# A change to a kernel

A Trainium2 kernel in raw Bass. Each change is traced through the code before it is run; then its result is given, and at the end why.

## The inputs

From the reference program:

~~~python
D_MODEL = 1024
BATCH = 1
SEQ = 256
DEPTH = 2
DEC_BATCH = 8
DEC_SEQ = 4
PAST_LEN = 256
PAGE_SIZE = 128
HEAD_DIM = 64
N_HEADS_A = 8
N_KV_A = 2
N_IDX_HEADS = 4
D_IDX = 64
IDX_TOPK_MAX = 256
N_HEADS_B = 8
N_KV_B = 2
MOBA_BLOCK = 256
MOBA_TOPK_MAX = 3
N_GROUPS = 4
EXPERTS_PER_GROUP = 8
N_EXPERTS = N_GROUPS * EXPERTS_PER_GROUP
D_EXPERT = 256
TOPK_IN_GROUP = 2
MOE_ROW_BLOCK = 128
ROPE_THETA = 10000.0
RMS_EPS = 1e-6
Q_BLOCK_DSA = 128
Q_BLOCK_MOBA = 32
WIDTH_A = N_HEADS_A * HEAD_DIM
KV_WIDTH_A = N_KV_A * HEAD_DIM
WIDTH_B = N_HEADS_B * HEAD_DIM
KV_WIDTH_B = N_KV_B * HEAD_DIM
IN_SPLITS = (WIDTH_A, KV_WIDTH_A, KV_WIDTH_A, N_IDX_HEADS * D_IDX, D_IDX, N_IDX_HEADS,
             WIDTH_B, KV_WIDTH_B, KV_WIDTH_B, D_MODEL, D_MODEL)
D_IN = sum(IN_SPLITS)
kernel_name = 'dsa_moba_hier_moe_decoder_step'
~~~

The reference program's inputs, by name, type and shape:

~~~text
x_prompt: float32 [1, 256, 1024]
x_sample: float32 [8, 4, 1024]
c_prompt: float32 [1, 1024]
c_sample: float32 [8, 1024]
cache_k_a: float32 [2, 20, 128, 2, 64]
cache_v_a: float32 [2, 20, 128, 2, 64]
cache_idx_k: float32 [2, 20, 128, 64]
cache_k_b: float32 [2, 20, 128, 2, 64]
cache_v_b: float32 [2, 20, 128, 2, 64]
page_table: int32 [8, 2]
w_ada: float32 [2, 1024, 6144]
b_ada: float32 [2, 6144]
g_mix: float32 [2, 1024]
w_in: float32 [2, 1024, 3908]
w_proj_a: float32 [2, 512, 1024]
w_proj_b: float32 [2, 512, 1024]
w_out: float32 [2, 1024, 1024]
g_ffn: float32 [2, 1024]
w_router_group: float32 [2, 1024, 4]
b_router_group: float32 [2, 4]
w_router_expert: float32 [2, 1024, 32]
b_router_expert: float32 [2, 32]
w_exp_gate: float32 [2, 32, 1024, 256]
w_exp_up: float32 [2, 32, 1024, 256]
w_exp_down: float32 [2, 32, 256, 1024]
g_final: float32 [1024]
~~~

## The kernel

This version passes the check below. Parts that the changes do not touch are left out, as marked.

~~~python
from contextlib import ExitStack
import concourse.bass as bass
import numpy as np
from concourse import mybir
F32 = mybir.dt.float32
I32 = mybir.dt.int32
ALU = mybir.AluOpType
ACT = mybir.ActivationFunctionType
AX = mybir.AxisListType.X
D = 1024
DEPTH = 2
NP, NB, TS = 256, 8, 4
NS = NB * TS
T = NP + NS
PAGE, PAGES, POOL = 128, 2, 20
PAST = PAGE * PAGES
HD = 64
NH, NKV, GQ = 8, 2, 4
NIDX = 4
N_EXP, D_EXP, N_GRP = 32, 256, 4
KEEP_P, KEEP_S = 64, 65
EPS = 1e-6
SCALE = HD ** -0.5
OFF = -1.0e30
KD = D // 128
NCOND = 1 + NB
NMOD = 6 * KD
SH1, SC1, GT1, SH2, SC2, GT2 = (i * KD for i in range(6))
PAIR = 2048
RING = 12
PAIRS = 144
ROUNDS = PAIRS // RING
P_MOD0 = 0
P_QI, P_KW, P_KAB, P_V, P_QA, P_QB, P_GATE = 8, 9, 10, 11, 12, 14, 16
P_MOD1, P_MOD2 = 24, 32
P_PROJ, P_OUT, P_EXP = 40, 44, 48
SLOTS = 2 * T
BLK = 32
MAXBLK = T // BLK
SLOTP = SLOTS + BLK
SB = [(i * 128, min(128, SLOTS - i * 128)) for i in range((SLOTS + 127) // 128)]
C_ID, C_ONE, C_LOW, C_SUM, C_ROW = (i * 128 for i in range(5))
C_ROT = C_ONE
C_HEAD = 640
C_COS = C_HEAD + 4
C_SIN = C_COS + T
C_CB1 = C_SIN + T
C_CB0 = C_CB1 + 128
C_SM = C_CB1 + 256
C_REV = C_SM + T
C_END = C_REV + T
S_WR = 0
S_GM = S_WR + KD * 36
S_GF = S_GM + KD
S_BA = S_GF + KD
S_BR = S_BA + NMOD
S_END = S_BR + 36
CHUNKS = ["qi0", "qi1", "ki", "ka", "kb"] + [f"qa{i}" for i in range(4)] + [f"qb{i}" for i in range(4)]
UNITS = [("b", 0, 0), ("b", 0, 1), ("b", 1, 0), ("b", 1, 1), ("b", 2, 0),
         ("a", 0, 0), ("a", 0, 1), ("a", 1, 0), ("a", 1, 1), ("a", 2, 0)]
def turned(u):
    return 1 if UNITS[u][1] == 0 else 2
BETWEEN = [[f"g{n}"] for n in range(16)] + [["mod1"], ["mt1"], ["mod2"], [], ["mt2"], []]
GATHERS = [(k, hf) for hf in range(2) for k in range(KD)]
FAR = 4
NEXT_EARLY = 2
# ... lines 67 to 92 left out
PLAN = [(l, name) for l in range(DEPTH) for name in plan(l)]
NBANK = 4
def stream(l):
    dense = [(l, pair) for pair in range(P_QI, P_EXP)]
    if l == 0:
        dense = [(l, P_MOD0 + k) for k in range(KD)] + dense
    if l + 1 < DEPTH:
        dense += [(l + 1, P_MOD0 + k) for k in range(KD)]
    return dense + [(l, P_EXP + j) for j in range(3 * N_EXP) if j not in APART]
EXTRA = 8
ROUND = RING // 3
LATE = 1 + 4 * ROUND
TAIL = LATE + 3
APART = range(3 * LATE, 3 * LATE + EXTRA)
STREAM = [entry for l in range(DEPTH) for entry in stream(l)]
AT = {entry: i for i, entry in enumerate(STREAM)}
SOFT = [5 if u[1] == 2 else 7 for u in UNITS]
EXPS = [2 if u[1] == 2 else 4 for u in UNITS]
IX = 68
R_HOT, R_GAP, R_SEL0, R_SEL, R_WTS, ROUTE = 23, 24, 38, 45, 60, 64
def soft_end(u):
    return sum(SOFT[:u + 1])
class Banks:
    def __init__(self, full, drained, psum):
        self.full, self.drained, self.psum = full, drained, psum
        self.place = {job: (i % NBANK, i // NBANK) for i, job in enumerate(PLAN)}
    def ap(self, l, name):
        return self.psum[self.place[l, name][0]][:, :]
    def wait_free(self, eng, l, name):
        b, i = self.place[l, name]
        eng.wait_ge(self.drained[b], i + 1)
    def wait_full(self, eng, l, name):
        b, i = self.place[l, name]
        eng.wait_ge(self.full[b], i + 1)
    def wait_drained(self, eng, l, name):
        b, i = self.place[l, name]
        eng.wait_ge(self.drained[b], i + 2)
    def filled(self, ins, l, name):
        ins.then_inc(self.full[self.place[l, name][0]], 1)
    def done(self, ins, l, name):
        ins.then_inc(self.drained[self.place[l, name][0]], 1)
class Signal:
    def __init__(self, sem, per, ahead=0):
        self.sem, self.ahead, self.n, self.l = sem, ahead, 0, 0
        self.per = per if isinstance(per, tuple) else (per,) * DEPTH
    def begin(self, l):
        assert l == 0 or self.n == self.per[l - 1], (self.sem.name, self.n)
        self.l, self.n = l, 0
    def up(self, ins):
        self.n += 1
        assert self.n <= self.per[self.l], (self.sem.name, self.n)
        ins.then_inc(self.sem, 1)
    def wait(self, eng, l, n=None):
        n = self.per[l] if n is None else n
        eng.wait_ge(self.sem, sum(self.per[:l]) + n + self.ahead)
    def wait_so_far(self, eng, l):
        assert l == self.l
        self.wait(eng, l, self.n)
def begin(l, *signals):
    for signal in signals:
        signal.begin(l)
def bc(ap, shape):
    return ap.to_broadcast(shape)
def decoder_trunk(nc, wstream, small, consts, pages, page_table, x_in, c_in, gfin,
                  y_out, ka_out, kb_out, ki_out, vp_out, vs_out):
    with ExitStack() as ctx:
        def sb(name, shape, dt=F32):
            return ctx.enter_context(nc.sbuf_tensor(name, shape, dt))
        def sem(name):
            return ctx.enter_context(nc.semaphore(name))
# ... lines 163 to 185 left out
        fold = sb("fold", [128, 32])
# ... lines 187 to 189 left out
        def carve(at, *shape):
            n = int(np.prod(shape))
            a = work[:, at:at + n]
            if len(shape) == 2:
                return a.rearrange("p (a b) -> p a b", b=shape[1])
            if len(shape) == 3:
                return a.rearrange("p (a b c) -> p a b c", b=shape[1], c=shape[2])
            return a
# ... lines 198 to 200 left out
        q.update(ki=ki[:, :], ka=ka[:, :], kb=kb[:, :])
# ... lines 202 to 231 left out
        gu = mraw[:, :]
# ... lines 233 to 240 left out
        P = [ctx.enter_context(nc.psum_tensor(f"ps{i}", [128, 512], F32)) for i in range(8)]
        pgu, pgut, py, pzs = P[4:]
# ... lines 243 to 263 left out
        gu_done, gu_kept, gut_done = sem("gu_done"), sem("gu_kept"), sem("gut_done")
        silu_done, hdn_ready = sem("silu_done"), sem("hdn_ready")
# ... lines 266 to 308 left out
        def within(at):
            return nc.s_assert_within(at, 0, SLOTS, skip_runtime_bounds_check_because="blocks start inside the expert's slots")
# ... lines 311 to 314 left out
        def hold(eng, count):
            eng.reg_alu(count, count, 0, ALU.max)
        def diag(t, rows0, rows, at=0, width=16):
            base = t[rows0:rows0 + rows, 0, at:at + 1]
            return bass.AP(base.tensor, base.offset, [list(base.ap[0]), [64, NB // 2], [48, 2], [1, width]])
        def unit_keys(u):
            return [128, 256, T][UNITS[u][1]]
        def by_seq(ap, n):
            return ap.rearrange("p k (b t) -> p k b t", t=TS)
# ... lines 324 to 328 left out
            def load_pages(of, w0, n, s):
                for b in range(NB):
                    for p in range(PAGES):
                        page = sp.value_load(ptab[0:1, b * PAGES + p:b * PAGES + p + 1], min_val=0, max_val=POOL - 1)
                        src = pages[bass.ds(page + of * POOL, 1), :, w0 * 128:(w0 + n) * 128]
                        sp.dma_start(pg[:, b, 0:n, p * PAGE:(p + 1) * PAGE],
                                     src.rearrange("o p (n k) -> p (o n) k", n=n)).then_inc(s, 16)
            def load_extra(of, j):
                sp.dma_start(extra[j], wstream[of * PAIRS + P_EXP + APART[j]]).then_inc(extra_w[j], 16)
# ... lines 338 to 367 left out
        def _(g):
# ... lines 369 to 375 left out
            for i in range(1, 4):
                part = within_slots[i * BLK:(i + 1) * BLK, :]
                nc.gpsimd.tensor_scalar(part, part, -1.0 * i * BLK, None, ALU.add).then_inc(slots_made, 1)
                g.wait_ge(slots_made, i + 1)
            g.sem_inc(cosed.sem, 1)
            g.wait_ge(zeroed, 4)
            def step(signal, ins):
                signal.up(ins)
                signal.wait_so_far(g, l)
# ... lines 385 to 390 left out
            for l in range(DEPTH):
# ... lines 392 to 429 left out
                with g.Fori(0, N_EXP) as e:
                    first = g.value_load(table[0:1, 0, bass.ds(e, 1)], min_val=0, max_val=SLOTS)
                    nblk = g.value_load(table[0:1, 1, bass.ds(e, 1)], min_val=1, max_val=MAXBLK)
                    with g.Fori(0, nblk) as b:
                        n = g.snap(seen, min_val=0, max_val=200)
                        at = within(first + b * BLK)
                        g.wait_ge(gu_done, n + 1)
                        nc.gpsimd.tensor_copy(xs[:, :, :], xsort[:, :, bass.ds(at, BLK)]).then_inc(x_staged, 1)
                        g.wait_ge(x_staged, n + 1)
                        g.reg_add(seen, seen, 1)
        @block.tensor
        def _(pe):
# ... lines 442 to 451 left out
            def add_square(k):
                return mm(pgu[:, 0:T], ones, h[:, k, :], start=(k == 0), stop=(k == KD - 1))
# ... lines 454 to 461 left out
            for l in range(DEPTH):
                begin(l, ss, shift, logits, counted, next_done, far)
                def weights(pair, of=l):
                    i = AT[of, pair]
                    pe.wait_ge(w_in[i % RING], 16 * (i // RING + 1))
                    return ring[:, i % RING, :]
                def job(name):
                    assert PLAN[len(issued)] == (l, name), (PLAN[len(issued)], name)
                    issued.append(name)
                    banks.wait_free(pe, l, name)
                    return banks.ap(l, name)
                def dense(out, w, rhs, stride=128, k0=0, n=KD):
                    for k in range(n):
                        last = mm(out, w[:, (k0 + k) * stride:(k0 + k) * stride + 128], rhs(k),
                                  start=(k == 0), stop=(k == n - 1))
                    return last
                used_up = []
                def keep_warm(n):
                    for _ in range(n):
                        mm(pzs[:, :], ident, cs[:, 0:512], start=True, stop=True, skip_group_check=True)
                def free_after(name):
                    used_up.append(name)
                def free_used():
                    while used_up:
                        banks.wait_full(pe, l, used_up.pop(0))
                        pe.sem_inc(w_free, 1)
                def filled(ins, name):
                    banks.filled(ins, l, name)
                    free_used()
                def squares(m, n0):
                    if m:
                        sq.wait(pe, l, n0 + m)
                        last = add_square(m - 1)
                        if m == KD:
                            ss.up(last)
                def modulation(r, of, name):
                    ps = job(name)
                    for k in range(KD):
                        w = weights((P_MOD0, P_MOD1, P_MOD2)[r] + k, of)
                        for c in range(4):
                            last = mm(ps[32 * c:32 * c + 32, :], sc[:, k, :], w[:, c * 512:(c + 1) * 512],
                                      start=(k == 0), stop=(k == KD - 1), skip_group_check=True)
                        if k < KD - 1:
                            last.then_inc(w_free, 1)
                    filled(last, name)
                    free_after(name)
                def next_modulation(part):
                    for k in part:
                        w = weights(P_MOD0 + k, l + 1)
                        for c in range(4):
                            last = mm(pzs[32 * c:32 * c + 32, :], sc[:, k, :], w[:, c * 512:(c + 1) * 512],
                                      start=(k == 0), stop=(k == KD - 1), skip_group_check=True)
                        if k < KD - 1:
                            last.then_inc(w_free, 1)
                        else:
                            next_done.up(last)
                            next_done.wait(pe, l)
                            pe.sem_inc(w_free, 1)
                def turn_modulation(raw, name):
                    ps = job(name)
                    if raw == "next":
                        next_kept.wait(pe, l)
                    else:
                        banks.wait_drained(pe, l, raw)
                    for j in range(4):
                        last = nc.tensor.transpose(ps[:, j * 128:(j + 1) * 128], mraw[:, j * 128:(j + 1) * 128], ident)
                    filled(last, name)
# ... lines 529 to 531 left out
                def project(c, w, t):
                    ps = job(f"p.{c}")
                    for k in range(KD):
                        if c == "qi0" and l:
                            normed.wait(pe, l, k + 1)
                        elif c == "qi0" and k % 2:
                            norm1.wait(pe, l, 4 + (k + 1) // 2)
                        elif c == "qi0":
                            normed.wait(pe, l, k // 2 + 1)
                        last = mm(ps[:, 0:T], w[:, t * 1024 + k * 128:t * 1024 + (k + 1) * 128], h[:, k, :],
                                  start=(k == 0), stop=(k == KD - 1))
                    filled(last, f"p.{c}")
                def sample_scores(ps, qp, new_keys, part, p0, n):
                    hold(pe, seen)
                    for new in (True, False):
                        for odd in range(2):
                            for c in range(4):
                                b = 2 * c + odd
                                rhs = new_keys[p0:p0 + n, NP:T] if new else pg[p0:p0 + n, b, part, :]
                                last = mm(ps[32 * c:32 * c + 32, PAST:T] if new else ps[32 * c:32 * c + 32, 0:PAST],
                                          qp[p0:p0 + n, b, :], rhs, start=(odd == 0), stop=(odd == 1), skip_group_check=True)
                    return last
# ... lines 554 to 612 left out
                for i, c in enumerate(CHUNKS[5:]):
# ... lines 614 to 616 left out
                    if i == 0:
                        ps = job("v2")
                        banks.wait_drained(pe, l, "vt")
                        filled(mm(ps[0:NS, 0:256], fold[:, :], vparts, start=True, stop=True), "v2")
                    if i % 2:
                        free_after(f"p.{c}")
# ... lines 623 to 724 left out
                for m in range(KD):
# ... lines 726 to 730 left out
                    w = weights(P_PROJ + m // 2)[:, (m % 2) * 1024:(m % 2) * 1024 + 1024]
                    for half, c in enumerate("ab"):
                        ps = job(f"y{c}{m}")
                        if m == 0 and half == 0:
                            banks.wait_drained(pe, l, f"o{len(UNITS) - 1}")
                        last = dense(ps[:, 0:T], w, lambda k: yT[:, 4 * half + k, :], k0=4 * half, n=4)
                        filled(last, f"y{c}{m}")
                    if m % 2:
                        free_after(f"yb{m}")
                def route_logits(k):
                    xgain.wait(pe, l, 2 * (k + 1))
                    for tb in range(3):
                        last = mm(py[:, tb * 36:(tb + 1) * 36], hs4[:, k, :] if tb == 2 else h[:, k, tb * 128:(tb + 1) * 128],
                                  sm[:, l, S_WR + k * 36:S_WR + (k + 1) * 36], start=(k == 0 and tb == 0), stop=(k == KD - 1),
                                  skip_group_check=True)
                    if k == KD - 1:
                        logits.up(last)
# ... lines 748 to 758 left out
                def square_sums(of, first):
                    for tb in range(2):
                        mm(pgut[:, tb:tb + 1], of[:, tb * 128:(tb + 1) * 128], ones[:, 0:1], start=(first and tb == 0), stop=not first,
                           skip_group_check=True)
                    for c in range(4):
                        last = mm(pgut[32 * c:32 * c + 32, 2:3], of[:, NP:T], ones[:, 0:1], start=False, stop=not first,
                                  skip_group_check=True)
                    return last
# ... lines 767 to 794 left out
                route.wait(pe, l, R_HOT)
                mm(pgut[:, 96:160], ones, hot[:, 0:2, :], start=True, stop=True)
                counted.up(mm(pgut[:, 160:192], ones[0:NS, :], hot[0:NS, 2, :], start=True, stop=True))
                mm(ps[:, 0:64], cs[:, C_LOW:C_LOW + 128], hot[:, 0:2, :], start=True, stop=False, skip_group_check=True)
                mm(ps[:, 64:96], seqs[NS:2 * NS, :], hot[NS:2 * NS, 2, :],
# ... lines 800 to 809 left out
                def gather(hf, k0):
                    part = slice(hf * T, (hf + 1) * T)
                    outs = []
                    for c in range(4):
# ... lines 814 to 818 left out
                    for tb in range(2):
                        if k0 == 0:
                            route.wait(pe, l, (R_SEL0, R_SEL)[hf] - 4 + 2 * tb)
                        for c in range(4):
                            mm(outs[c][:, 0:T], hrow[:, tb, (k0 + c) * 128:(k0 + c + 1) * 128], sel[:, tb, part],
                               start=(tb == 0), stop=False, skip_group_check=True)
                    if k0 == 0:
                        route.wait(pe, l, (R_SEL0, R_SEL)[hf])
                    for c in range(4):
                        last = mm(outs[c][:, 0:T], hrow_s[32 * c:32 * c + 32, k0 // 4 * 128:k0 // 4 * 128 + 128],
                                  sel[32 * c:32 * c + 32, 2, part], start=False, stop=True, skip_group_check=True)
                        if k0:
                            filled(last, f"x{k0 + c}.{hf}")
# ... lines 832 to 851 left out
                for k in range(KD):
# ... lines 853 to 855 left out
                    c = k % 4
                    last = mm(pgu[32 * c:32 * c + 32, :], xsort[:, k, 0:BLK], ws[k // 4][:, c * 512:(c + 1) * 512],
                              start=(k < 4), stop=(k >= 4), skip_group_check=True)
                last.then_inc(gu_done, 1)
                route.wait(pe, l)
                zbanks = [banks.psum[b] for b in range(NBANK)] + [pzs]
                def clear():
                    for k in range(FAR, KD):
                        banks.wait_drained(pe, l, f"x{k}.1")
                    for z in zbanks:
                        last = mm(z[:, :], bc(zero[:, 0:1], [1, 128]), bc(zero[:, 0:1], [1, 512]), start=True, stop=False, skip_group_check=True)
                    last.then_inc(cleared, 1)
                    pe.wait_ge(cleared, l + 1)
                def expert_weight(e, i, rounds=0):
                    j = 3 * e + i
                    if j in APART:
                        pe.wait_ge(extra_w[APART.index(j)], 16 * (l + 1))
                        return extra[APART.index(j)]
                    at = AT[l, P_EXP + j]
                    pe.wait_ge(w_in[at % RING], rounds * 16 + 16 * (at // RING + 1))
                    return ring[:, at % RING, :]
                def combine(n, last_one=False):
                    pe.wait_ge(y_kept, n + 1)
                    pe.wait_ge(comb_ready, n + 1)
                    for i in range(2):
                        for c in range(4):
                            mm(zbanks[c][:, i * NP:(i + 1) * NP], yb[32 * c:32 * c + 32, i * 128:(i + 1) * 128],
                               comb[32 * c:32 * c + 32, 0:NP], start=False, stop=last_one, skip_group_check=True)
                    for c in range(4):
                        last = mm(pzs[32 * c:32 * c + 32, 0:256], comb[32 * c:32 * c + 32, NP:T], yb[32 * c:32 * c + 32, :],
                                  start=False, stop=last_one, skip_group_check=True)
                    last.then_inc(combined, 1)
                def down(n, e, rounds=0):
                    w = expert_weight(e, 2, rounds)
                    pe.wait_ge(hdn_ready, n + 1)
                    for f in range(2):
                        for c in range(4):
                            last = mm(py[32 * c:32 * c + 32, 0:256], hdn[:, f, :], w[:, f * D + c * 256:f * D + (c + 1) * 256],
                                      start=(f == 0), stop=(f == 1), skip_group_check=True)
                    last.then_inc(y_done, 1)
                def up(ws):
                    n = pe.snap(seen, min_val=0, max_val=200)
                    pe.wait_ge(x_staged, n + 1)
                    for k in range(KD):
                        c = k % 4
                        last = mm(pgu[32 * c:32 * c + 32, :], xs[:, k, :], ws[k // 4][:, c * 512:(c + 1) * 512],
                                  start=(k < 4), stop=(k >= 4), skip_group_check=True)
                    last.then_inc(gu_done, 1)
                    return n
                def turn(n):
                    pe.wait_ge(gu_kept, n + 1)
                    for i in range(4):
                        last = mm(pgut[:, i * BLK:(i + 1) * BLK], gu[:, i * 128:(i + 1) * 128], fold[:, :], start=True, stop=True)
                    last.then_inc(gut_done, 1)
                def turn_and_combine(n):
                    turn(n)
                    combine(n)
                    pe.reg_add(seen, seen, 1)
                def look_ahead(next_blocks):
                    pe.reg_mov(blocks, blocks_ahead)
                    pe.reg_mov(blocks_ahead, pe.value_load(next_blocks, min_val=1, max_val=MAXBLK))
                    return pe.snap(blocks, min_val=1, max_val=MAXBLK)
                def first_expert(next_blocks):
                    hold(pe, seen)
                    ws = [expert_weight(0, i) for i in range(2)]
                    more = look_ahead(next_blocks)
                    clear()
                    turn(pe.snap(seen, min_val=0, max_val=200))
                    pe.sem_inc(combined, 1)
                    pe.reg_add(seen, seen, 1)
                    with pe.If(more > 1):
                        with pe.Fori(1, more) as b:
                            n = up(ws)
                            down(n, 0)
                            turn_and_combine(n)
                    pe.wait_ge(gu_done, pe.snap(seen, min_val=0, max_val=200) + 1)
                    pe.sem_inc(w_free, 2)
                def expert(e, next_blocks, rounds=0):
                    ws = [expert_weight(e, i, rounds) for i in range(2)]
                    hold(pe, seen)
                    n = up(ws)
                    more = look_ahead(next_blocks)
                    down(n, e - 1, rounds)
                    with pe.If(more > 1):
                        with pe.Fori(1, more) as b:
                            turn_and_combine(pe.snap(seen, min_val=0, max_val=200))
                            down(up(ws), e, rounds)
# ... lines 943 to 964 left out
                for i in range(2):
                    last = nc.tensor.transpose(pgut[:, i * 128:(i + 1) * 128], gu[:, i * 128:(i + 1) * 128], ident)
                last.then_inc(zs_turned, 1)
                for m in range(KD):
                    sq.wait(pe, l, KD + m + 1)
                    mm(pgu[:, 0:NP], ones, squared[:, m, 0:NP], start=(m == 0), stop=(m == KD - 1))
                sqs.wait(pe, l)
                for m in range(KD):
                    last = mm(pgu[:, NP:T], ones, squared[:, m, NP:T], start=(m == 0), stop=(m == KD - 1))
                ss.up(last)
                if l + 1 < DEPTH:
# ... lines 976 to 978 left out
        def _(a):
            act = nc.scalar.activation
            a.dma_start(gf[:, :], gfin).then_inc(extra_in, 16)
            a.dma_start(ptab[:, :], page_table).then_inc(extra_in, 16)
            a.wait_ge(zeroed, 4)
            a.wait_ge(cond_in, 16)
            act(sc[:, :, :], sc[:, :, :], ACT.Silu).then_inc(silu_c, 1)
            a.wait_ge(start_in, 16 * 2)
            for k in range(KD):
                act(h[:, k, :], x[:, k, :], ACT.Square).then_inc(sq.sem, 1)
            seen = a.alloc_register("act_blocks")
            a.reg_mov(seen, 0)
            for l in range(DEPTH):
                def copy_out(name, out, src):
                    banks.wait_full(a, l, name)
                    banks.done(act(out, src, ACT.Copy), l, name)
                def square_root(which, ap):
                    mean.wait(a, l, which + 1)
                    root.up(act(ap, ap, ACT.Sqrt))
                def between(names):
                    for name in names:
                        if name[0] == "g":
                            banks.wait_full(a, l, name)
                            banks.done(act(gate[:, int(name[1:]), :], banks.ap(l, name)[:, 0:T], ACT.Sigmoid), l, name)
                        elif name[:3] == "mod":
                            copy_out(name, mraw[:, :], banks.ap(l, name))
                begin(l, root, exps, rexp, sq, normed, sqs, shift_kept, next_kept, far_kept, shift_rows)
                square_root(0, rms[:, :])
                if l == 0:
                    between(["mod0"])
                    norm1.wait(a, l, 4)
                    for k in range(0, KD, 2):
                        normed.up(act(h[:, k, 0:NP], h[:, k, 0:NP], ACT.Identity, scale=gsc[:, 0, k, 0:1], bias=mod[:, SH1 + k, 0:1]))
                else:
                    for k in range(KD):
                        norm1.wait(a, l, 4 + k + 1)
                        normed.up(act(h[:, k, 0:NP], h[:, k, 0:NP], ACT.Identity, bias=mod[:, SH1 + k, 0:1]))
                def raw(c):
                    i = CHUNKS.index(c)
                    ps = banks.ap(l, f"p.{c}")
                    banks.wait_full(a, l, f"p.{c}")
                    act(q[c], ps[:, 0:T], ACT.Copy)
                    if i >= 3:
                        roped.wait(a, l, i - 2)
                    for p0 in range(0, 128, HD):
                        act(swapped[i % 3][p0:p0 + 32, :], ps[p0 + 32:p0 + 64, 0:T], ACT.Copy, scale=-1.0)
                        ins = act(swapped[i % 3][p0 + 32:p0 + 64, :], ps[p0:p0 + 32, 0:T], ACT.Copy)
                    banks.done(ins, l, f"p.{c}")
                raw("qi0")
# ... lines 1028 to 1032 left out
                banks.wait_full(a, l, "wi")
                act(wi[:, 0:2, :], ps[:, 0:8].rearrange("p (t c) -> p t c", c=4), ACT.Copy)
                banks.done(act(wi[0:NS, 2, :], ps[0:NS, 8:12], ACT.Copy), l, "wi")
                raw("kb")
                for tb in range(2):
                    keys = 128 * (tb + 1)
                    relu = scores[tb][:, 0:NIDX * keys].rearrange("p (i h k) -> p h i k", i=2, h=2)
                    for half in range(2):
                        name = f"L{tb}.{half}"
                        banks.wait_full(a, l, name)
                        banks.done(act(relu[:, half, :, :], banks.ap(l, name)[:, 0:2 * keys].rearrange("p (i k) -> p i k", i=2),
                                       ACT.Relu), l, name)
                for tb in range(2):
# ... lines 1046 to 1051 left out
                for i in range(len(UNITS) + 1):
# ... lines 1053 to 1062 left out
                    if i < len(UNITS):
# ... lines 1064 to 1067 left out
                        for j in range(n):
                            exps.up(act(s[:, j, :], s[:, j, :], ACT.Exp, bias=stat[:, 1, j:j + 1], accum_out=stat[:, 2, j:j + 1]))
                    between(BETWEEN[2 * i + 1])
                    if i:
# ... lines 1072 to 1088 left out
                shift.wait(a, l, 1)
                shift_kept.up(act(shw, py[0:NCOND, 112:148], ACT.Copy))
                for k in range(KD):
                    xmix.wait(a, l, k + 1)
                    if k > 1:
                        sq_added.wait(a, l, max(1, k - 2))
                    sq.up(act(sqt[k % 2], x[:, k, :], ACT.Square))
                square_root(1, dest[:, 15, :])
                norm2.wait(a, l)
                for n in range(4):
                    tb = n // 2
                    banks.wait_full(a, l, f"h{n}")
                    banks.done(act(hrow[:, tb, (n % 2) * 512:(n % 2 + 1) * 512], banks.ap(l, f"h{n}"), ACT.Copy,
                                   scale=dest[:, 15, tb:tb + 1]), l, f"h{n}")
                banks.wait_full(a, l, "hs")
                shift_rows.up(act(yb[:, :], banks.ap(l, "hs")[:, 256:512], ACT.Copy))
                route.wait(a, l, 5)
                rexp.up(act(e4, d4, ACT.Exp))
                route.wait(a, l, R_GAP)
                rexp.up(act(dest[:, 6, :], dest[:, 5, :], ACT.Exp))
                if l + 1 < DEPTH:
                    next_done.wait(a, l)
                    next_kept.up(act(mraw[:, :], pzs[:, :], ACT.Copy))
                rexp.wait(a, l)
                act(stat[:, 0, 0:1], stat[:, 0, 0:1], ACT.Silu).then_inc(silu_set, 1)
                a.wait_ge(silu_set, l + 1)
                for k, hf in GATHERS:
                    def gathered(ps):
                        return act(xsort[:, k, hf * T:(hf + 1) * T], ps[:, 0:T], ACT.Identity, bias=mod[:, SH2 + k, 0:1])
                    if k < FAR:
                        far.wait(a, l, hf * FAR + k + 1)
                        far_kept.up(gathered(far_banks[k][:, :]))
                    else:
                        banks.wait_full(a, l, f"x{k}.{hf}")
                        banks.done(gathered(banks.ap(l, f"x{k}.{hf}")), l, f"x{k}.{hf}")
                hold(a, seen)
                with a.Fori(0, N_EXP) as e:
                    nblk = a.value_load(table[0:1, 1, bass.ds(e, 1)], min_val=1, max_val=MAXBLK)
                    with a.Fori(0, nblk) as b:
                        n = a.snap(seen, min_val=0, max_val=200)
                        a.wait_ge(gu_done, n + 2)
                        act(gu, pgu[:, :], ACT.Copy).then_inc(gu_kept, 1)
                        a.wait_ge(gut_done, n + 1)
                        act(sg, pgut[:, 0:2 * BLK].rearrange("p (i s) -> p i s", i=2), ACT.Silu).then_inc(silu_done, 1)
                        a.reg_add(seen, seen, 1)
                total = a.snap(seen, min_val=1, max_val=200)
                a.wait_ge(combined, total + l + 1)
                act(gu[:, 0:256], pzs[:, 0:256], ACT.Copy).then_inc(zs_kept, 1)
                for k in range(KD):
                    zp.wait(a, l, k + 1)
                    sq.up(act(squared[:, k, 0:NP], x[:, k, 0:NP], ACT.Square))
                xmoe.wait(a, l)
                sqs.up(act(squared[:, :, NP:T], x[:, :, NP:T], ACT.Square))
                a.wait_ge(rows_out, (l + 1) * (16 * 5))
            a.wait_ge(final, 1)
            act(rms[:, :], rms[:, :], ACT.Sqrt).then_inc(final_rt, 1)
            for k in range(0, KD, 4):
                a.wait_ge(final, 2 + k + 4)
                a.dma_start(y_out[:, k:k + 4, :], h[:, k:k + 4, :]).then_inc(y_stored, 16)
            a.wait_ge(y_stored, 16 * 2)
            a.wait_ge(rows_out, DEPTH * 16 * 5)
        @block.vector
        def _(d):
            V = nc.vector
            d.sem_inc(roped.sem, 1)
            d.sem_inc(y_kept, 1)
            d.sem_inc(comb_ready, 1)
            d.wait_ge(start_in, 16 * 2)
            d.wait_ge(extra_in, 16 * 2)
            V.tensor_reduce(fold[:, :], ident.rearrange("p (c s) -> p s c", c=4), AX, ALU.add).then_inc(fold_made, 1)
            for c in range(4):
                V.tensor_copy(seqs[0:NCOND, c * NS:(c + 1) * NS].rearrange("p (b t) -> p b t", t=TS),
                              bc(ident[0:NCOND, 1:NCOND].unsqueeze(2), [NCOND, NB, TS])).then_inc(seqs_made, 1)
            V.tensor_copy(seqs[NS:2 * NS, :].rearrange("p (c t) -> p c t", t=NS),
                          bc(cs[NS:2 * NS, C_LOW + NS:C_LOW + 2 * NS].unsqueeze(1), [NS, 4, NS])).then_inc(seqs_made, 1)
            seen = d.alloc_register("dve_blocks")
            d.reg_mov(seen, 0)
            for l in range(DEPTH):
# ... lines 1167 to 1169 left out
                def scales():
                    ss.wait(d, l, 0)
                    mean.up(V.tensor_scalar(rms[:, :], pgu[:, 0:T], 1.0 / D, EPS, ALU.mult, ALU.add))
                    root.wait(d, l, 1)
                    norm1.up(V.reciprocal(rms[:, :], rms[:, :]))
                    norm1.wait_so_far(d, l)
                hs = by_seq(h[:, :, NP:T], KD)
                hs_shape = [128, KD, NB, TS]
                def add_bias(r, of, name):
                    shape = [128, 4, 4, NCOND]
                    banks.wait_full(d, l, name)
                    banks.done(V.tensor_tensor(
                        mod[:, r * 16:(r + 1) * 16, :].rearrange("p (c j) n -> p c j n", c=4),
                        banks.ap(l, name).rearrange("p (j c n) -> p c j n", j=4, c=4)[:, :, :, 0:NCOND],
                        bc(sm[:, of, S_BA + r * 16:S_BA + (r + 1) * 16].rearrange("p (c j) -> p c j", c=4).unsqueeze(3), shape),
                        ALU.add), l, name)
                    banks.wait_drained(d, l, name)
                def gain(which, of, g0, s0):
                    mods.up(V.scalar_tensor_tensor(gsc[:, which, :, :], mod[:, s0:s0 + KD, :], 1.0,
                                                   bc(sm[:, of, g0:g0 + KD].unsqueeze(2), [128, KD, NCOND]), ALU.add, ALU.mult))
                    mods.wait_so_far(d, l)
# ... lines 1191 to 1208 left out
                def rope(c):
                    i = roped.n
                    banks.wait_drained(d, l, f"p.{c}")
                    rot = swapped[i % 3]
                    turned_in.up(V.tensor_tensor(rot, rot, sin, ALU.mult))
                    turned_in.wait_so_far(d, l)
                    cosed.wait(d, l, i + 1)
                    roped.up(V.tensor_tensor(q[c], ropecos[i % 2], rot, ALU.add))
                def step(ins):
                    ix.up(ins)
                    ix.wait_so_far(d, l)
# ... lines 1220 to 1303 left out
                for m in range(KD):
                    for half, c in enumerate("ab"):
                        banks.wait_drained(d, l, f"g{8 * half + m}")
                        banks.wait_full(d, l, f"y{c}{m}")
                        gm = gate[:, 8 * half + m, :]
                        banks.done(V.tensor_tensor(gm, gm, banks.ap(l, f"y{c}{m}")[:, 0:T], ALU.mult), l, f"y{c}{m}")
                    banks.wait_drained(d, l, f"ya{m}")
                    banks.wait_drained(d, l, f"yb{m}")
                    merged.up(V.tensor_tensor(gate[:, m, :], gate[:, m, :], gate[:, 8 + m, :], ALU.add))
                def add_gated(name, m, gt, signal):
                    ps = banks.ap(l, name)
                    banks.wait_full(d, l, name)
                    if m:
                        signal.wait_so_far(d, l)
                    xtmp.up(V.tensor_tensor(tmp4, ps[:, NP:T].rearrange("p (b t) -> p b t", t=TS),
                                            bc(mod[:, gt + m, 1:NCOND].unsqueeze(2), [128, NB, TS]), ALU.mult))
                    banks.done(V.scalar_tensor_tensor(x[:, m, 0:NP], ps[:, 0:NP], mod[:, gt + m, 0:1], x[:, m, 0:NP],
                                                      ALU.mult, ALU.add), l, name)
                    xtmp.wait_so_far(d, l)
                    signal.up(V.tensor_tensor(x[:, m, NP:T], x[:, m, NP:T], rms[:, 0:NS], ALU.add))
# ... lines 1324 to 1332 left out
                def r(ins):
                    route.up(ins)
                    route.wait_so_far(d, l)
                def trio(i):
                    return dest[:, i, :]
                def spread(ap, n):
                    return bc(ap.unsqueeze(2), [128, 3, n])
                def first_best(vals, best, out, n, tmp):
                    r(V.tensor_reduce(best, vals, AX, ALU.max))
                    r(V.tensor_tensor(tmp, vals, spread(best, n), ALU.subtract))
                    r(V.scalar_tensor_tensor(out, tmp, 0.0, bc(cs[:, C_REV:C_REV + n].unsqueeze(1), [128, 3, n]),
                                             ALU.is_ge, ALU.mult))
                    r(V.tensor_reduce(trio(4), out, AX, ALU.max))
                    r(V.tensor_tensor(out, out, spread(trio(4), n), ALU.is_equal))
                ss.wait(d, l, 1)
                mean.up(V.tensor_scalar(trio(15), pgut[:, 0:3], 1.0 / D, EPS, ALU.mult, ALU.add))
                root.wait(d, l, 2)
                norm2.up(V.reciprocal(trio(15), trio(15)))
# ... lines 1351 to 1374 left out
                ps = banks.ap(l, "rank")
                r(V.tensor_reduce(cnt[:, 0, :], pgut[:, 96:192].rearrange("p (t e) -> p e t", t=3), AX, ALU.add))
                r(V.tensor_tensor_scan(cnt[:, 1, :], cs[:, C_ONE:C_ONE + N_EXP], cnt[:, 0, :], 0.0, ALU.mult, ALU.add))
                r(V.tensor_tensor(cnt[:, 1, :], cnt[:, 1, :], cnt[:, 0, :], ALU.subtract))
# ... lines 1379 to 1387 left out
                for hf, seen_sel in enumerate((R_SEL0, R_SEL)):
                    part = slice(hf * T, (hf + 1) * T)
                    if hf:
                        r(V.tensor_scalar(dest[:, 13:15, :], dest[:, 9:11, :], -1.0, 2.0 * T, ALU.mult, ALU.add))
                    for tb in range(3):
                        r(V.tensor_scalar(sel[:, tb, part], rev, dest[:, 11 + 2 * hf, tb:tb + 1], None, ALU.is_equal))
                        route.up(V.scalar_tensor_tensor(sel[:, tb, part], rev, dest[:, 12 + 2 * hf, tb:tb + 1],
                                                        sel[:, tb, part], ALU.is_equal, ALU.add))
                    assert route.n == seen_sel, route.n
                route.wait_so_far(d, l)
                r(V.tensor_copy(table[:, 0, 0:N_EXP], cnt[0:1, 1, :]))
                r(V.tensor_scalar(cnt[0:1, 2, :], cnt[0:1, 0, :], BLK + 0.5, 1.0, ALU.is_ge, ALU.add))
                for n in range(2, MAXBLK):
                    r(V.scalar_tensor_tensor(cnt[0:1, 2, :], cnt[0:1, 0, :], n * BLK + 0.5, cnt[0:1, 2, :], ALU.is_ge, ALU.add))
                r(V.tensor_copy(table[:, 1, 0:N_EXP], cnt[0:1, 2, :]))
                r(V.tensor_copy(table[:, 1, N_EXP:N_EXP + 1], cs[0:1, C_ONE:C_ONE + 1]))
# ... lines 1404 to 1408 left out
                r(V.tensor_tensor(trio(8), trio(7), trio(6), ALU.mult))
                assert route.n == R_WTS, route.n
                shape = [128, N_EXP, MAXBLK]
                own = slot.rearrange("p (e b) -> p e b", b=MAXBLK)
                within_e = bc(within_slots[:, :].unsqueeze(1), shape)
                d.wait_ge(slots_made, 4)
                r(V.tensor_tensor(own, within_e, bc(cnt[:, 0, :].unsqueeze(2), shape), ALU.is_ge))
                r(V.scalar_tensor_tensor(own, own, 4.0 * SLOTS, within_e, ALU.mult, ALU.add))
                r(V.tensor_tensor(own, own, bc(cnt[:, 1, :].unsqueeze(2), shape), ALU.add))
                r(V.memset(comb, 0.0))
                assert route.n == ROUTE, route.n
                def take(name, out, src):
                    banks.wait_full(d, l, name)
                    banks.done(V.tensor_copy(out, src), l, name)
                take("rows", rows4, banks.ap(l, "rows")[0:4, 0:T])
                if l + 1 < DEPTH:
                    add_bias(0, l + 1, "next_t")
                    gain(0, l + 1, S_GM, SC1)
                for i in range(4):
                    take(f"bc{i}", drow[:, i, :], banks.ap(l, f"bc{i}")[:, 0:T])
                for i in range(4):
                    banks.wait_drained(d, l, f"bc{i}")
                hold(d, seen)
                with d.Fori(0, N_EXP) as e:
                    nblk = d.value_load(table[0:1, 1, bass.ds(e, 1)], min_val=1, max_val=MAXBLK)
                    with d.Fori(0, nblk) as b:
                        n = d.snap(seen, min_val=0, max_val=200)
                        at = d.snap(e * MAXBLK + b, min_val=0, max_val=N_EXP * MAXBLK - 1)
                        d.wait_ge(comb_ready, n + 1)
                        for i in range(2):
                            V.scalar_tensor_tensor(hit[i], drow[:, 2 + i, :], slot[:, bass.ds(at, 1)], drow[:, i, :],
                                                   ALU.is_equal, ALU.mult).then_inc(hits, 1)
                        d.wait_ge(silu_done, n + 1)
                        V.tensor_tensor(hdn, sg, pgut[:, 2 * BLK:4 * BLK].rearrange("p (i s) -> p i s", i=2), ALU.mult).then_inc(hdn_ready, 1)
                        d.wait_ge(combined, n + l + 1)
                        d.wait_ge(hits, n + n + 2)
                        V.tensor_tensor(comb, hit[0], hit[1], ALU.add).then_inc(comb_ready, 1)
                        d.wait_ge(y_done, n + 1)
                        V.tensor_copy(yb[:, :], py[:, 0:256]).then_inc(y_kept, 1)
                        d.reg_add(seen, seen, 1)
                total = d.snap(seen, min_val=1, max_val=200)
                d.wait_ge(combined, total + l + 1)
                for m in range(KD):
                    zp.up(V.scalar_tensor_tensor(x[:, m, 0:NP], banks.psum[m // 2][:, (m % 2) * NP:(m % 2 + 1) * NP],
                                                 mod[:, GT2 + m, 0:1], x[:, m, 0:NP], ALU.mult, ALU.add))
                d.wait_ge(zs_turned, l + 1)
                zs = zs_rows.rearrange("p (i c b t) -> p i c b t", i=2, c=4, t=TS)
                for i in range(2):
                    xtmp.up(V.tensor_tensor(zs[:, i], pgut[:, i * 128:(i + 1) * 128].rearrange("p (c b t) -> p c b t", c=4, t=TS),
                                            bc(mod[:, GT2:GT2 + KD, 1:NCOND].rearrange("p (c i) b -> p i c b", i=2)[:, i].unsqueeze(3),
                                               [128, 4, NB, TS]), ALU.mult))
                xtmp.wait_so_far(d, l)
                xs_new = x[:, :, NP:T].rearrange("p (c i) s -> p c i s", i=2)
                xmoe.up(V.tensor_tensor(xs_new, xs_new, zs_rows.rearrange("p (i c s) -> p c i s", i=2, c=4), ALU.add))
                if l + 1 < DEPTH:
                    begin(l + 1, norm1)
                    xmoe.wait_so_far(d, l)
                    norm1.up(V.tensor_tensor(hs, by_seq(x[:, :, NP:T], KD), bc(gsc[:, 0, :, 1:NCOND].unsqueeze(3), hs_shape), ALU.mult))
            ss.wait(d, DEPTH, 0)
            V.tensor_scalar(rms[:, :], pgu[:, 0:T], 1.0 / D, EPS, ALU.mult, ALU.add).then_inc(final, 1)
            d.wait_ge(final_rt, 1)
            V.reciprocal(rms[:, :], rms[:, :]).then_inc(final, 1)
            d.wait_ge(final, 2)
            for k in range(KD):
                V.scalar_tensor_tensor(h[:, k, :], x[:, k, :], gf[:, k:k + 1], rms[:, :], ALU.mult, ALU.mult).then_inc(final, 1)
def constants():
    c = np.zeros((128, C_END), np.float32)
# ... lines 1476 to 1489 left out
    pos = np.concatenate([np.arange(NP), PAST + np.tile(np.arange(TS), NB)]).astype(np.float32)
    half = HD // 2
    inv = np.power(np.float32(10000.0), -np.arange(half, dtype=np.float32) / np.float32(half)).astype(np.float32)
    ang = pos[None, :] * inv[p % half][:, None]
    c[:, C_COS:C_COS + T] = np.cos(ang)
    c[:, C_SIN:C_SIN + T] = np.sin(ang)
# ... lines 1496 to 1502 left out
def kernel(x_prompt, x_sample, c_prompt, c_sample, cache_k_a, cache_v_a, cache_idx_k, cache_k_b, cache_v_b,
# ... lines 1504 to 1507 left out
    def arr(a):
        return np.asarray(a)
    def cols(w):
        return w.reshape(-1, 128, w.shape[-1]).transpose(1, 0, 2)
# ... lines 1512 to 1517 left out
    QA, KA, VA, QI, KI, WI, QB, KB, VB, GA, GB = (slice(at[i], at[i + 1]) for i in range(11))
    heads = [np.concatenate([np.arange(64 * j, 64 * j + 64), np.arange(64 * (j + 4), 64 * (j + 4) + 64)]) for j in range(4)]
    def put(l, pair, t, w):
        w = cols(w)
        ws[l, pair, :, t * 1024:t * 1024 + w.shape[1] * w.shape[2]] = w.reshape(128, -1)
    for l in range(DEPTH):
# ... lines 1524 to 1536 left out
        for m in range(8):
            part = slice(m * 128, (m + 1) * 128)
            put(l, P_GATE + m // 2, m % 2, wl[:, GA][:, part])
            put(l, P_GATE + 4 + m // 2, m % 2, wl[:, GB][:, part])
            put(l, P_PROJ + m // 2, m % 2, np.concatenate([arr(w_proj_a)[l][heads[j]][:, part] for j in range(4)]
                                                          + [arr(w_proj_b)[l][heads[j]][:, part] for j in range(4)]))
            put(l, P_OUT + m // 2, m % 2, arr(w_out)[l][:, part])
        for e in range(N_EXP):
            both = np.concatenate([arr(w_exp_gate)[l, e], arr(w_exp_up)[l, e]], axis=1)
# ... lines 1546 to 1558 left out
    def keys_across(a):
        return arr(a).reshape(DEPTH * POOL, PAGE, -1).transpose(0, 2, 1)
# ... lines 1561 to 1570 left out
    i = {n: nc.dram_tensor(n, a.shape, mybir.dt.from_np(a.dtype), kind="ExternalInput").ap() for n, a in ins.items()}
    o = {n: nc.dram_tensor("out_" + n, s, F32, kind="ExternalOutput").ap() for n, s in outs.items()}
# ... lines 1573 to 1577 left out
    def rows(a):
        return a.transpose(0, 2, 1)
    def prompt(a):
        return np.ascontiguousarray(a[:, :NP]).reshape(DEPTH, 1, NP, -1)
    def sample(a):
        return np.ascontiguousarray(a[:, NP:]).reshape(DEPTH, NB, TS, -1)
    vv = np.concatenate([g["vp"].reshape(DEPTH, NP, 256), g["vs"]], axis=1)
    parts = [rows(g["ka"]), vv[..., :128], rows(g["kb"]), vv[..., 128:], rows(g["ki"])]
    def by_head(a, i):
        return a.reshape(a.shape[:3] + (NKV, HD)) if i < 4 else a
# ... lines 1588 to 1590 left out
~~~

## The check

Each version is built for the chip and then run in the instruction-level simulator with its race detector on. The run must end, and the outputs must be finite and agree with the reference within bounds. A version can fail by a data race, a semaphore race, a deadlock, NaN or inf, wrong values, a read of memory that it has not written, or a refusal by the build. The simulator fills memory that was never written with NaN and refuses most reads of bytes that still belong to an earlier tile. The race detector takes semaphore waits and drains, with what follows from them, as order. Queue order serves between TensorE's matmuls and transposes, except in the row-tile case below; on another engine it does not order a compute instruction's write after an earlier compute instruction's read, whatever the distance. It also counts as data races, when nothing orders them, two engines on one PSUM bank and 32-partition quadrant, reads included; two matmuls from different row tiles of one tiling mode into one bank and quadrant; and two Pool instructions in which different Q7 cores both read or both write the same 16 partitions, the cores being counted from each operand's start partition. A wait on an engine's compute instruction covers its earlier compute instructions. Most reads of SBUF or PSUM bytes last written under another tensor's name are refused, padding included.

## Change 1, to the kernel above

~~~diff
--- before.py
+++ after.py
@@ -903,9 +903,10 @@
                     last.then_inc(gu_done, 1)
                     return n
                 def turn(n):
-                    pe.wait_ge(gu_kept, n + 1)
-                    for i in range(4):
-                        last = mm(pgut[:, i * BLK:(i + 1) * BLK], gu[:, i * 128:(i + 1) * 128], fold[:, :], start=True, stop=True)
+                    for half in range(2):
+                        pe.wait_ge(gu_kept, n + n + half + 1)
+                        for i in range(2 * half, 2 * half + 2):
+                            last = mm(pgut[:, i * BLK:(i + 1) * BLK], gu[:, i * 128:(i + 1) * 128], fold[:, :], start=True, stop=True)
                     last.then_inc(gut_done, 1)
                 def turn_and_combine(n):
                     turn(n)
@@ -1127,7 +1128,9 @@
                     with a.Fori(0, nblk) as b:
                         n = a.snap(seen, min_val=0, max_val=200)
                         a.wait_ge(gu_done, n + 2)
-                        act(gu, pgu[:, :], ACT.Copy).then_inc(gu_kept, 1)
+                        for half in range(2):
+                            part = slice(half * 256, (half + 1) * 256)
+                            act(gu[:, part], pgu[:, part], ACT.Copy).then_inc(gu_kept, 1)
                         a.wait_ge(gut_done, n + 1)
                         act(sg, pgut[:, 0:2 * BLK].rearrange("p (i s) -> p i s", i=2), ACT.Silu).then_inc(silu_done, 1)
                         a.reg_add(seen, seen, 1)
~~~

### Trace

1. Hunks in order.
   - PE `turn(n)`: the single `gu_kept` wait for n+1 becomes two waits, for 2n+1 and 2n+2. Each is followed by two of the four matmuls from `gu` (that is, `mraw`, SBUF) into `pgut` (P[5]).
   - ACT block loop: one 512-column copy `pgu` (P[4]) to `gu` becomes two 256-column copies, each adding 1 to `gu_kept`.

2. Columns. Half 0 copies 0:256 and half 1 copies 256:512. In `turn`, half 0 runs i = 0, 1, reading 0:128 and 128:256. Half 1 runs i = 2, 3, reading 256:384 and 384:512. Outputs are `pgut` columns 0:32, 32:64, 64:96 and 96:128, as before. All 512 columns are written before they are read, each pair behind its own half.

3. Counts. ACT starts `seen` at 0 before the layer loop and adds 1 per block.
   - Block 0 raises `gu_kept` to 1, then 2; PE waits 1, then 2.
   - Block 1: 3 and 4 against waits 3 and 4.
   - Block 57: 115 and 116 against waits 115 and 116.
   - A last block total-1: 2·total-1 and 2·total on both sides.

   The second layer carries on, since neither `seen` is cleared in printed code. Could `gu_kept` have a starting increment, as `y_kept` and `comb_ready` do? ACT for block n waits `gut_done` n+1, which comes from `turn(n)`, and the old `turn(n)` needed block n's own copy at n+1. A start of 1 would have let it read `gu` before that copy, so the start is 0 and doubling is exact.

4. Deadlock? ACT performs both copies before its `gut_done` wait for n+1. PE needs both copies and then increments `gut_done` once. Neither half requires the other engine between copies, so no cycle forms.

5. Is `gu` overwritten while PE reads it? ACT block n+1 writes half 0 after its wait for `gut_done` n+1, attached to the fourth matmul of `turn(n)`. Matmuls complete in program order per the Trainium skill's TensorE page, so all four reads precede either new copy. For a layer's first block, ACT waits `gu_done` n+2, issued by PE after the earlier `mraw` transposes. The new second copy follows in the same queue.

6. Can `pgu` be overwritten before half 1 is read? `first_expert` calls `turn` and then `up`. In `expert`'s loop, `turn_and_combine` precedes `down(up(ws), e, rounds)`. The final wait in `turn(n)` is 2n+2, which covers both reads of `pgu`. Between waits 2n+1 and 2n+2 PE issues only matmuls to `pgut`, so ACT's half 1 read of P[4] overlaps writes to P[5]. The PSUM collision rule is per bank and quadrant; these banks differ.

7. The first two matmuls can now start earlier. Do they hit an old reader of `pgut`? ACT's `silu` of block n-1 precedes the half 0 copy of block n on ACT, and a wait on an engine's compute instruction covers its earlier compute instructions. DVE's read `pgut[:, 2 * BLK:4 * BLK]` for block n-1 carries `hdn_ready`. PE passes `pe.wait_ge(hdn_ready, n + 1)` in `down(n, ...)` before `turn(n)` in the loops. `down(n)` serves block n-1, so a starting increment of `hdn_ready` must sit in unprinted code; this ordering does not rest on `gu_kept`. Layer start has `route.wait(pe, l)` after DVE's count read of `pgut`. These orders survive.

8. Accumulation flags. Every transpose matmul is a complete group with `start=True, stop=True`. Clearing the bank's written bits leaves data intact, and no group of that bank stays open across the new wait.

9. Same-engine pair on ACT: the copies write disjoint columns and read disjoint columns, so they have no dependency. Operands are fp32 PSUM to fp32 SBUF with 128 partitions, starting at byte 0 or 1024, legal for ScalarE. No memory is added.

10. Semaphore race? All printed `gu_kept` increments come from ACT, in queue order, so one definite increment meets each wait. The expression `n + n + half + 1` has the shape of DVE's `n + n + 2`, with n up to 200. Whether PE has registers to spare is not shown. The names `half` and `part` in ACT clash with no printed later use.

11. Lines 943 to 964 are left out; another direct wait on `gu_kept` there would see a doubled count. Printed code has only the one in `turn`.

12. Weighing: no failure follows from the printed lines. The riskiest new access is the early write of `pgut` after only half 0. It is closed by ACT order for `silu` and by the `hdn_ready` wait in `down` for DVE. `pgu` reuse is closed by the wait for 2n+2. The forecast is a pass, with slight doubt over unseen waits and registers.

Verdict before the run: it passes the check (chance of passing: 90 in 100).

### Result

The version passed the check. It also gave the right result on a Trainium2 chip.

## Why change 1 passed

A near version failed with a data race:

~~~text
PsumBankConflict: PSUM bank conflict (core 0): Activation READ(ps5) and the earlier PE WRITE(ps5) both use PSUM bank 5, partitions 0-31, and nothing orders them: the earlier instruction is PE instruction #978 and engine Activation is only synchronized with PE instructions through #976.
Prior Instruction I-3409 :  PE Matmult out=[dt.float32@ps5_set+96:[[512, 128], [1, 32]]] in=[dt.float32@fold_set:[[32, 128], [1, 32]], dt.float32@mraw_set+384:[[512, 128], [1, 128]]] start_tensor_calc=True stop_tensor_calc=True tile_size=(128, 128) tile_position=(0, 0)  update:S[gut_done]++1
[cut]
~~~

From that version to this one:

~~~diff
--- before.py
+++ after.py
@@ -908,5 +908,5 @@
                         for i in range(2 * half, 2 * half + 2):
                             last = mm(pgut[:, i * BLK:(i + 1) * BLK], gu[:, i * 128:(i + 1) * 128], fold[:, :], start=True, stop=True)
-                        last.then_inc(gut_done, 1)
+                    last.then_inc(gut_done, 1)
                 def turn_and_combine(n):
                     turn(n)
@@ -1132,5 +1132,5 @@
                             part = slice(half * 256, (half + 1) * 256)
                             act(gu[:, part], pgu[:, part], ACT.Copy).then_inc(gu_kept, 1)
-                        a.wait_ge(gut_done, n + n + 1)
+                        a.wait_ge(gut_done, n + 1)
                         act(sg, pgut[:, 0:2 * BLK].rearrange("p (i s) -> p i s", i=2), ACT.Silu).then_inc(silu_done, 1)
                         a.reg_add(seen, seen, 1)
@@ -1443,5 +1443,4 @@
                                                    ALU.is_equal, ALU.mult).then_inc(hits, 1)
                         d.wait_ge(silu_done, n + 1)
-                        d.wait_ge(gut_done, n + n + 2)
                         V.tensor_tensor(hdn, sg, pgut[:, 2 * BLK:4 * BLK].rearrange("p (i s) -> p i s", i=2), ALU.mult).then_inc(hdn_ready, 1)
                         d.wait_ge(combined, n + l + 1)
~~~

The easiest place to break is the way back. `turn(n)` now works in two halves, yet ACT's Silu reads `pgut[:, 0:2 * BLK]`, and all four matmuls write that one bank. The version keeps one `last.then_inc(gut_done, 1)` after both halves, on the i = 3 matmul, and `a.wait_ge(gut_done, n + 1)` waits for it. TensorE matmuls complete in program order (TensorE page), so that count covers all four.

The near version incremented `gut_done` once per half and let ACT wait for `n + n + 1`, which is the first half only. Its message shows this: ACT is synchronized through PE #976, while #978 writes `ps5` at +96 from `mraw` at +384, which is i = 3. The columns Silu wants, 0 to 63, were ready; columns 64 to 127 of the same bank could still be being written, since nothing ordered ACT's read after those matmuls. The deciding rule, in the message and the PSUM page, is bank and 32-partition quadrant, whatever the columns. The PSUM page says such a collision raises an error on the chip; the near version's chip behaviour was not run.

The forward side holds too: ACT raises `gu_kept` twice per block, PE waits for 2n+1 and 2n+2, and each half of `gu` is written before its two matmuls.

The trace in hindsight. The forecast was right. Steps 2 and 3 decided it: the column halves match, and the counts recompute, block 57 giving 115 and 116. Step 5 states the key fact, `gut_done` on the fourth matmul, but uses it only for overwriting `gu`. The trace never tests ACT's Silu read of `pgut` against the second half's writes, the spot where the near version failed. 

Step 5's order for a layer's first block, step 7's starting increment of `hdn_ready`, and step 11 rest on left-out lines. Step 6 leaves out `n = up(ws)` at the top of `expert`, whose preceding turn is not printed. The pass settles step 10's doubt about registers; on step 11's it shows only that no other wait on `gu_kept` made this run fail.

To carry over. When a TensorE step that writes one PSUM bank and 32-partition quadrant is split into halves, check that any other engine's read of that bank and quadrant, even when its own columns were finished by the first half, waits for the last matmul of the last half, or that the last half waits for that read.
